# A change to a kernel

A Trainium2 kernel in raw Bass for eight cores. Each change is traced through the code before it is run; then its result is given, and at the end why.

## The inputs

From the reference program:

~~~python
D_MODEL = 1024
BATCH = 4
SEQ = 4096
DEPTH = 1
DEC_BATCH = 16
DEC_SEQ = 16
PAST_LEN = 2048
CHUNK = 64
D_MIX = D_MODEL
D_POOL = D_MIX // 2
D_CONV = D_MIX - D_POOL
POOL_WINDOWS = (2, 4, 8, 16)
N_POOL_GROUPS = len(POOL_WINDOWS)
POOL_GROUP = D_POOL // N_POOL_GROUPS
POOL_STATE = max(POOL_WINDOWS) - 1
N_CONV_HEADS = 8
CONV_WIDTH = 3
CONV_STATE = CONV_WIDTH - 1
D_IN = D_POOL + 3 * D_CONV
N_MEM = 256
N_XHEADS = 4
XHEAD_DIM = D_MODEL // N_XHEADS
D_FF = 4 * D_MODEL
EPS = 1e-6
kernel_name = 'hybrid_pool_conv_stream_encoder_step'
def setup_inputs(seed: int = 0) -> dict:
    key = jax.random.key(seed)
    ks = iter(jax.random.split(key, 40))
    def nrm(shape, scale):
        return jax.random.normal(next(ks), shape, jnp.float32) * scale
    def gain(shape):
        return 1.0 + nrm(shape, 0.05)
    L = DEPTH
    return {
        'x_prompt': nrm((BATCH, SEQ, D_MODEL), 1.0),
        'x_sample': nrm((DEC_BATCH, DEC_SEQ, D_MODEL), 1.0),
        'state_pool': nrm((L, DEC_BATCH, POOL_STATE, D_POOL), 1.0),
        'state_conv': nrm((L, DEC_BATCH, CONV_STATE, D_CONV), 1.0),
        'cache_mem_k': nrm((L, DEC_BATCH, N_MEM, N_XHEADS, XHEAD_DIM), 1.0),
        'cache_mem_v': nrm((L, DEC_BATCH, N_MEM, N_XHEADS, XHEAD_DIM), 1.0),
        'mem_prompt': nrm((BATCH, N_MEM, D_MODEL), 1.0),
        'g_mix_pre': gain((L, D_MODEL)),
        'w_in': nrm((L, D_MODEL, D_IN), D_MODEL ** -0.5),
        'w_pool': nrm((L, N_POOL_GROUPS, POOL_GROUP, POOL_GROUP), POOL_GROUP ** -0.5),
        'pool_scale': 0.5 + nrm((L, D_POOL), 0.1),
        'w_conv': nrm((L, CONV_WIDTH, D_CONV), CONV_WIDTH ** -0.5),
        'g_pool_out': gain((L, D_POOL)),
        'g_conv_out': gain((L, D_CONV)),
        'w_out': nrm((L, D_MIX, D_MODEL), D_MIX ** -0.5),
        'g_mix_post': gain((L, D_MODEL)),
        'g_mem': gain((L, D_MODEL)),
        'w_k': nrm((L, D_MODEL, N_XHEADS, XHEAD_DIM), D_MODEL ** -0.5),
        'w_v': nrm((L, D_MODEL, N_XHEADS, XHEAD_DIM), D_MODEL ** -0.5),
        'g_x_pre': gain((L, D_MODEL)),
        'w_q': nrm((L, D_MODEL, N_XHEADS, XHEAD_DIM), D_MODEL ** -0.5),
        'w_co': nrm((L, N_XHEADS, XHEAD_DIM, D_MODEL), D_MODEL ** -0.5),
        'g_x_post': gain((L, D_MODEL)),
        'g_ff_pre': gain((L, D_MODEL)),
        'w_up': nrm((L, D_MODEL, D_FF), D_MODEL ** -0.5),
        'w_down': nrm((L, D_FF, D_MODEL), D_FF ** -0.5),
        'g_ff_post': gain((L, D_MODEL)),
    }
~~~

## The kernel

This version passes the check below. Parts that the changes do not touch are left out, as marked.

~~~python
import numpy as np
import concourse.bass as bass
import concourse.mybir as mybir
from concourse.bass_utils import run_bass_kernel_spmd
F32 = mybir.dt.float32
BF16 = mybir.dt.bfloat16
AF = mybir.ActivationFunctionType
ALU = mybir.AluOpType
_ESZ = {F32: 4, BF16: 2, mybir.dt.int32: 4, mybir.dt.uint8: 1}
def _esz(dt):
    return _ESZ[dt]
def ap_rects(ap):
    t = ap.tensor
    name = t.name
    esz = _esz(ap.dtype)
    a = list(ap.ap)
    off = int(ap.offset)
    space = str(t.space)
    if "DRAM" in space.upper() or "HBM" in space.upper():
        lo = off
        hi = off
        for st, cnt in a:
# ... lines 23 to 32 left out
        c0 = off % rowlen
# ... lines 34 to 39 left out
    c0 = off % rowlen
# ... lines 41 to 71 left out
def _ov(r, q):
    return r[0] < q[1] and q[0] < r[1] and r[2] < q[3] and q[2] < r[3]
def _covers(big, small):
    return big[0] <= small[0] and big[1] >= small[1] and big[2] <= small[2] and big[3] >= small[3]
class Op:
    __slots__ = ("eng", "idx", "fn", "is_dma", "deps", "needs_signal", "sigval",
                 "sem", "semval", "name")
    def __init__(self, eng, fn, is_dma, name):
        self.eng = eng
        self.fn = fn
        self.is_dma = is_dma
        self.deps = {}
        self.needs_signal = False
        self.sigval = None
        self.sem = None
        self.semval = None
        self.name = name
# ... lines 89 to 106 left out
    def __init__(self, rect, writer, readers):
        self.rect = rect
        self.writer = writer
        self.readers = readers
class Prog:
    ENGS = ["pe", "act", "dve", "pool", "sp"]
    def __init__(self, nc, n_dma_sems=None):
        self.nc = nc
        self.ops = {e: [] for e in self.ENGS}
        self.state = {}
        self.n_dma_sems = n_dma_sems or {"sp": 20, "pool": 10, "act": 6}
        self.dma_rr = {e: 0 for e in self.ENGS}
        self.dma_last = {}
    def add(self, eng, fn, reads=(), writes=(), dma=False, name=""):
        op = Op(eng, fn, dma, name)
        op.idx = len(self.ops[eng])
        self.ops[eng].append(op)
        rkey = ("dma", id(op)) if dma else eng
        for ap in reads:
            tn, rects = ap_rects(ap)
            recs = self.state.setdefault(tn, [])
            for rect in rects:
                for rec in recs:
                    if _ov(rec.rect, rect):
                        if rec.writer is not None and rec.writer is not op:
                            op.deps.setdefault(rec.writer, "raw")
                            if op.deps[rec.writer] != "raw":
                                op.deps[rec.writer] = "raw"
                        rec.readers = [q for q in rec.readers if q[0] != rkey or not _covers(rect, q[1])]
                        rec.readers.append((rkey, rect, op))
        for ap in writes:
            tn, rects = ap_rects(ap)
            recs = self.state.setdefault(tn, [])
            for rect in rects:
                keep = []
                for rec in recs:
                    if _ov(rec.rect, rect):
                        if rec.writer is not None and rec.writer is not op:
                            op.deps.setdefault(rec.writer, "war")
                        for _, rr, rd in rec.readers:
                            if rd is not op and _ov(rr, rect):
                                op.deps.setdefault(rd, "war")
                        for piece in _minus(rec.rect, rect):
                            keep.append(Rec(piece, rec.writer, [q for q in rec.readers if _ov(q[1], piece)]))
                        continue
                    keep.append(rec)
                keep.append(Rec(rect, op, []))
                recs[:] = keep
        if dma:
            n = self.n_dma_sems[eng]
            slot = self.dma_rr[eng] % n
            self.dma_rr[eng] += 1
            prev = self.dma_last.get((eng, slot))
            op.sem = (eng, slot)
            op.semval = 16 if prev is None else prev.semval + 16
            if prev is not None:
                op.deps.setdefault(prev, "war")
            self.dma_last[(eng, slot)] = op
        return op
    def emit(self, final_wait_eng="sp"):
# ... lines 167 to 191 left out
        for e in ("pe", "act", "dve", "pool"):
            esem[e] = stack.enter_context(nc.semaphore("s_" + e))
        dsem = {}
        for e, n in self.n_dma_sems.items():
            for s in range(n):
                if (e, s) in self.dma_last:
                    dsem[(e, s)] = stack.enter_context(nc.semaphore("d_%s_%d" % (e, s)))
# ... lines 199 to 229 left out
            def _(eng):
                run("pe", eng)
            @block.scalar
            def _(eng):
                run("act", eng)
            @block.vector
            def _(eng):
                run("dve", eng)
            @block.gpsimd
            def _(eng):
                run("pool", eng)
            @block.sync
            def _(eng):
                run("sp", eng)
        stack.close()
    def stats(self):
        return {e: len(self.ops[e]) for e in self.ENGS}
NCORES = 8
D = 1024
TP = 2048
EPS = 1e-6
RING = 6
XH = 16
NB = 8
XW = 16 + NB * 128 + 32
MW = NB * 128 + 32
UW = 16 + NB * 128 + 64
VW = 2 + NB * 128 + 36
U_TILES = [[(0, 272), (272, 528), (528, 784), (784, 1072)], [(16, 528), (528, 1040)]]
A_TILES = [[(14, 368), (368, 720), (720, 1072)], [(16, 528), (528, 1040)]]
P_TILES = [[(0, 528), (528, 1072)], [(16, 528), (528, 1040)]]
P_AT = [(12, 16), (4, 8)]
MAP_AT = [[[(1, 8), (1, 9), (1, 10), (1, 11)], [(2, 3), (2, 5), (2, 7), (2, 9)], [(2, 11), (3, 0), (3, 2), (3, 4)]],
          [[(1, 4), (1, 5), (1, 6), (1, 7)], [(2, 2), (2, 3), (2, 4), (2, 5)]]]
F_TILES = [[(16, 368), (368, 720), (720, 1072)], [(16, 528), (528, 1040)]]
Q_TILES = [F_TILES[0], [(16, 400), (400, 784), (784, 1040)]]
SMP = "s"
# ... lines 267 to 279 left out
def build_program():
    nc = bass.Bass("TRN2", target_bir_lowering=False)
    P = Prog(nc, n_dma_sems={"sp": 24, "pool": 12, "act": 2})
    def din(name, shape, dt=F32):
        return nc.dram_tensor(name, list(shape), dt, kind="ExternalInput")
    def dout(name, shape, dt=F32):
        return nc.dram_tensor(name, list(shape), dt, kind="ExternalOutput")
# ... lines 287 to 301 left out
    kvsc = nc.dram_tensor("kvsc", [128, 2048], BF16, kind="Internal")
    vwsc = nc.dram_tensor("vwsc", [2, 128, 4096], BF16, kind="Internal")
    def sb(name, shape, dt=F32):
        return nc.alloc_sbuf_tensor(name, list(shape), dt)
    X = sb("X", [128, (NB + 1) * D])
    stg = sb("stg", [128, 2 * D])
    xT = sb("xT", [128, 8 * XW], BF16)
    mg = sb("mg", [128, 9216], BF16)
    un = sb("un", [128, 16896])
    ring = [sb("ring%d" % i, [128, 4096], BF16) for i in range(RING)]
    gp = sb("gp", [128, D])
    xsb = sb("xsb", [128, 2 * D], BF16)
    idf = sb("idf", [128, 128]); idb = sb("idb", [128, 128], BF16)
# ... lines 315 to 319 left out
    st = sb("st", [128, 16 * 8]); ast = sb("ast", [128, 11 * 12])
    psel = sb("psel", [128, 544])
    hu = sb("hu", [128, 64]); hv = sb("hv", [128, 8])
    psum = nc.alloc_psum_tensor("psum", [128, 4096], F32)
    psumb = psum.bitcast(BF16)
    unb = un.bitcast(BF16)
    mgf = mg.bitcast(F32)
    stgb = stg.bitcast(BF16)
    xsbf = xsb.bitcast(F32)
    def uf(off, n):
        return un[:, off // 4: off // 4 + n]
    def ub(off, n):
        return unb[:, off // 2: off // 2 + n]
# ... lines 333 to 336 left out
    def pick(ids):
        i = min(ids, key=lambda k: lru[k])
        lru_n[0] += 1
        lru[i] = lru_n[0]
        return i
    def bank():
        i = pick(bset[0])
        return psum[:, i * 512:(i + 1) * 512]
    def tbank():
        i = pick(tset[0])
        return psum[:, i * 512:(i + 1) * 512], psumb[:, i * 1024:(i + 1) * 1024]
    def pair():
        i = min((0, 2, 4), key=lambda k: max(lru[k], lru[k + 1]))
        lru_n[0] += 1
        lru[i] = lru[i + 1] = lru_n[0]
        return psum[:, i * 512:(i + 2) * 512]
    def mm(out, lhsT, rhs, start, stop):
        P.add("pe", lambda e: e.matmul(out, lhsT=lhsT, rhs=rhs, start=start, stop=stop),
              reads=[lhsT, rhs], writes=[out])
    def tr(out, in_, idn):
        P.add("pe", lambda e: e.transpose(out=out, in_=in_, identity=idn), reads=[in_, idn], writes=[out])
    def act(out, in_, func, scale=1.0, bias=None, accum=None):
        rd = [in_]
        wr = [out]
        kw = {}
        if bias is not None:
            kw["bias"] = bias
            rd.append(bias)
        if not isinstance(scale, float):
            rd.append(scale)
        if accum is not None:
            kw["accum_out"] = accum
            wr.append(accum)
        P.add("act", lambda e: e.activation(out=out, in_=in_, func=func, scale=scale, **kw), reads=rd, writes=wr)
    def tt(out, in0, in1, op):
        P.add("dve", lambda e: e.tensor_tensor(out=out, in0=in0, in1=in1, op=op), reads=[in0, in1], writes=[out])
    def ts(out, in0, s1, op0):
        rd = [in0] + ([] if isinstance(s1, float) else [s1])
        P.add("dve", lambda e: e.tensor_scalar(out=out, in0=in0, scalar1=s1, scalar2=None, op0=op0),
              reads=rd, writes=[out])
    def stt(out, in0, scalar, in1, op0, op1):
        rd = [in0, in1] + ([] if isinstance(scalar, float) else [scalar])
        P.add("dve", lambda e: e.scalar_tensor_tensor(out=out, in0=in0, scalar=scalar, in1=in1, op0=op0, op1=op1),
              reads=rd, writes=[out])
    def vcopy(out, in_):
        P.add("dve", lambda e: e.tensor_copy(out=out, in_=in_), reads=[in_], writes=[out])
    def vrecip(out, in_):
        P.add("dve", lambda e: e.reciprocal(out=out, in_=in_), reads=[in_], writes=[out])
    def vnegmax(out, in_):
        P.add("dve", lambda e: e.tensor_reduce(out=out, in_=in_, axis=mybir.AxisListType.X, op=ALU.max, negate=True),
              reads=[in_], writes=[out])
    def vmemset(ap, v):
        P.add("dve", lambda e: e.memset(ap, v), writes=[ap])
    def dma(q, out, in_, rd=True, wr=True):
        P.add(q, lambda e: e.dma_start(out=out, in_=in_), reads=[in_] if rd else [], writes=[out] if wr else [],
              dma=True)
    now = [0]
    inside = [False]
    order = [0]
    due = []
    def later(n, fn):
        order[0] += 1
        due.append((now[0] + n + (0 if inside[0] else 1), order[0], fn))
    def tick():
        now[0] += 1
        inside[0] = True
        while True:
            ready = [d for d in due if d[0] <= now[0]]
            if not ready:
                break
            d = min(ready, key=lambda r: r[0:2])
            due.remove(d)
            d[2]()
        inside[0] = False
    def drain():
        while due:
            tick()
    seq = _blocks()
    class Stream:
        def __init__(self):
            self.issued = 0
            self.pos = 0
            self.avail = list(range(RING))
            self.slot_of = {}
            self.held = []
        def view(self, i):
            return ring[self.slot_of[i]][:, :].rearrange("p (kc n) -> p kc n", kc=8)
        def load_first(self):
            wn, r, c = seq[0]
            self.slot_of[0] = self.avail.pop(0)
            dst = self.view(0)
            for k in range(2):
                src = wd[wn][r * 1024 + k * 512:r * 1024 + (k + 1) * 512, c * 512:(c + 1) * 512].rearrange(
                    "(kc p) n -> p kc n", p=128)
                d = dst[:, k * 4:(k + 1) * 4, :]
                P.add("pool", lambda e, src=src, d=d: e.dma_start(out=d, in_=src), reads=[halo] if k == 0 else [],
                      writes=[d], dma=True)
            self.issued = 1
            return dst[:, 0:4, :]
        def load(self, after=None):
            while self.issued < len(seq) and self.avail:
                wn, r, c = seq[self.issued]
                self.slot_of[self.issued] = self.avail.pop(0)
                if wn == "vw":
                    dma("pool", ring[self.slot_of[self.issued]][:, :], vwsc[c])
                    self.issued += 1
                    continue
                src = wd[wn][r * 1024:(r + 1) * 1024, c * 512:(c + 1) * 512].rearrange("(kc p) n -> p kc n", p=128)
                dst = self.view(self.issued)
                P.add("pool", lambda e, src=src, dst=dst: e.dma_start(out=dst, in_=src),
                      reads=[] if after is None else [after], writes=[dst], dma=True)
                self.issued += 1
        def next(self):
            i = self.pos
            self.pos += 1
            self.held.append(i)
            return self.view(i)
        def keep(self, k=0):
            return self.slot_of[self.held.pop(k)]
        def give(self, slot):
            self.avail.append(slot)
            self.load()
        def free(self, k=0):
            i = self.held.pop(k)
            self.avail.append(self.slot_of[i])
            self.load()
    stream = Stream()
    def rows(blk):
        return 32 if blk == SMP else 128
    def xcol(blk):
        return 16 + NB * 128 if blk == SMP else 16 + 128 * blk
    def Xs(blk):
        k = NB if blk == SMP else blk
        return X[0:rows(blk), k * D:(k + 1) * D]
    def stat(k, j, r):
        return st[0:r, k * 8 + j:k * 8 + j + 1]
    def skey(blk):
        return NB if blk == SMP else blk
    def rstd(ss, t, o, n):
        act(t, ss, AF.Ln, scale=1.0 / n, bias=epsb[0:t.shape[0], 0:1])
        act(o, t, AF.Exp, scale=-0.5)
    xs_rr = [0]
    def pre_a(Xap, r, key, on_act=False, xs=None, junk=None):
        if xs is None:
            k = xs_rr[0] % 2
            xs_rr[0] += 1
            xs = xsb[0:r, k * D:(k + 1) * D]
        act(xs if junk is None else junk, Xap, AF.Square, accum=stat(key, 3, r))
        rstd(stat(key, 3, r), stat(key, 4, r), stat(key, 5, r), D)
        if on_act:
            act(xs, Xap, AF.Copy, scale=stat(key, 5, r))
        else:
            ts(xs, Xap, stat(key, 5, r), ALU.mult)
        return xs
    def turn_rows(xs, r):
        tb = tbank()[1]
        for c in range(8):
            tr(tb[:, c * 128:c * 128 + r], xs[:, c * 128:(c + 1) * 128], idb[0:r, 0:r])
        return tb
    def pre_b(xs, r, gi, dst3):
        gain_out(turn_rows(xs, r), r, gi, dst3)
    def gain_out(tb, r, gi, dst3):
        src = tb.rearrange("p (c t) -> p c t", c=8)[:, :, 0:r]
        gb = gcs[:, gi * 8:(gi + 1) * 8].unsqueeze(2).to_broadcast([128, 8, r])
        tt(dst3, src, gb, ALU.mult)
    xT3 = xT[:, :].rearrange("p (c t) -> p c t", c=8)
    mg3 = mg[:, 0:8 * MW].rearrange("p (c t) -> p c t", c=8)
    def proj(w, jj, lo, hi):
        out = bank()[:, 0:hi - lo]
        for kc in range(8):
            mm(out, w[:, kc, jj * 128:(jj + 1) * 128], xT3[:, kc, lo:hi], kc == 0, kc == 7)
        return out
    WCO = lambda k, cc: pvt[:, 4 + k * 4 + cc: 5 + k * 4 + cc]
    GCO = lambda cc: pvt[:, 20 + cc:21 + cc]
    def load_gp(n):
        dma("sp", gp[:, :], gd[n][0:1, :].broadcast_to([128, D]), rd=False)
    U_OFF = 0
    V_OFF = 4 * UW * 4
    P_OFF = V_OFF + 4 * VW * 4
    S_OFF = P_OFF + 4 * MW * 2
    SW = [592, 528]
    sA_OFF = S_OFF
    sB_OFF = [sA_OFF + 16 * w for w in SW]
    SQ_OFF = [sB_OFF[g] + 12 * SW[g] for g in range(2)]
    RF_OFF = [o + 3072 for o in SQ_OFF]
# ... lines 522 to 525 left out
    US = lambda g, lo, hi: U3[:, g, 16 + NB * 128:UW].rearrange("p (b c) -> p b c", b=2)[:, :, lo:hi]
    VS = lambda g, lo, hi: V3[:, g, 2 + NB * 128:VW].rearrange("p (b c) -> p b c", b=2)[:, :, lo:hi]
    PEND = 16 + NB * 128
    def b2(ap):
        return ap.rearrange("p (b c) -> p b c", b=2)
    def ev_u(g, ps, lo, hi, on_dve):
        h1 = min(hi, PEND)
        if on_dve:
            vcopy(U3[:, g, lo:h1], ps[:, 0:h1 - lo])
        else:
            act(U3[:, g, lo:h1], ps[:, 0:h1 - lo], AF.Copy)
        if hi > PEND:
            act(US(g, 16, 32), b2(ps[:, PEND - lo:hi - lo]), AF.Copy)
    def ev_C(cc, ps, lo, hi):
        l1 = max(lo, 14)
        h1 = min(hi, PEND)
        act(V3[:, cc, l1 - 14:h1 - 14], ps[:, l1 - lo:h1 - lo], AF.Copy)
        if hi > PEND:
            act(VS(cc, 2, 18), b2(ps[:, PEND - lo:hi - lo]), AF.Copy)
    def ev_h(cc, ps, lo, hi):
        l1 = max(lo, 14)
        h1 = min(hi, PEND)
        v = V3[:, cc, l1 - 14:h1 - 14]
        tt(v, ps[:, l1 - lo:h1 - lo], v, ALU.mult)
        if hi > PEND:
            v = VS(cc, 2, 18)
            tt(v, b2(ps[:, PEND - lo:hi - lo]), v, ALU.mult)
    def pool_ops(grp, lo, hi):
        l1 = max(lo, 16)
        h1 = UW if hi > PEND else hi
        W = h1 - l1 + 16
# ... lines 557 to 562 left out
        def fin(g):
            w = 2 << g
            if grp == 0 and lo == 0:
                tt(cur[g][:, 16:32], cur[g][:, 16:32], invcs[:, g * 16:(g + 1) * 16], ALU.mult)
            stt(PL3[:, g, l1 - 16:p1 - 16], cur[g][:, 16:16 + n], 1.0 / w, U3[:, g, l1:p1], ALU.mult, ALU.subtract)
            if hi > PEND:
                cs = b2(cur[g][:, 16 + n:W])[:, :, 16:32]
                stt(b2(PL3[:, g, NB * 128:MW]), cs, 1.0 / w, US(g, 16, 32), ALU.mult, ALU.subtract)
        return [lambda: tt(sA[:, :, 1:W], u[:, :, 1:W], u[:, :, 0:W - 1], ALU.add),
                lambda: fin(0),
                lambda: tt(sB[:, :, 3:W], sA[:, 1:4, 3:W], sA[:, 1:4, 1:W - 2], ALU.add),
                lambda: fin(1),
                lambda: tt(sA[:, 2:4, 7:W], sB[:, 1:3, 7:W], sB[:, 1:3, 3:W - 4], ALU.add),
                lambda: fin(2),
                lambda: tt(sB[:, 2, 15:W], sA[:, 3, 15:W], sA[:, 3, 7:W - 8], ALU.add),
                lambda: fin(3)]
    nrm_rr = [0]
    rf_rr = [0]
    def norm_fin(grp, sq, n, wmat, cnt, src, scal, dst):
        k = nrm_rr[0] % 2
        o2 = tbank()[0][:, 0:n]
        mm(o2, wmat[:, :], sq, True, True)
        if wmat is ones:
            rf = xsbf[:, 512 * (rf_rr[0] % 2):512 * (rf_rr[0] % 2) + n]
            rf_rr[0] += 1
        else:
            rf = uf(RF_OFF[grp] + 2048 * k, n)
            nrm_rr[0] += 1
        act(rf, o2, AF.Ln, scale=1.0 / cnt, bias=epsb[:, 0:1])
        act(rf, rf, AF.Exp, scale=-0.5)
        later(1, lambda: stt(dst, src, scal, rf, ALU.mult, ALU.mult))
    sq_rr = [0]
    map_rr = [0]
    def sq_slot(grp, n, in_map=False):
        if in_map:
            k = map_rr[0] % 4
            map_rr[0] += 1
            return stgb[:, 512 * k:512 * k + n]
        k = sq_rr[0] % 3
        sq_rr[0] += 1
        return ub(SQ_OFF[grp] + 1024 * k, n)
    def pool_map(grp, g, lo, hi):
        l1 = max(lo, 16) - 16
        h1 = hi - 16
        n = h1 - l1
        out = bank()[:, 0:n]
        mm(out, wpool[:, g * 128:(g + 1) * 128], PL3[:, g, l1:h1], True, True)
        sq = sq_slot(grp, n, True)
        act(sq, out, AF.Square, scale=pvt[:, g:g + 1])
        later(1, lambda: norm_fin(grp, sq, n, ones, 128, out, psg[:, g:g + 1], mg3[:, g, l1:h1]))
    def conv_a(grp, cc):
        act(Z3[:, cc, 0:NB * 128], V3[:, cc, 0:NB * 128], AF.Copy, scale=WCO(0, cc))
        if grp == 0:
            act(b2(Z3[:, cc, NB * 128:MW]), VS(cc, 0, 16), AF.Copy, scale=WCO(0, cc))
    def conv_b(grp, cc, k):
        z = Z3[:, cc, 0:NB * 128]
        stt(z, V3[:, cc, k:k + NB * 128], WCO(k, cc), z, ALU.mult, ALU.add)
        if grp == 0:
            z = b2(Z3[:, cc, NB * 128:MW])
            stt(z, VS(cc, k, k + 16), WCO(k, cc), z, ALU.mult, ALU.add)
    def mix_B(grp, w, cc, lo, hi):
        lo = max(lo, 16)
        n = hi - lo
        ps = proj(w, cc, lo, hi)
        y = Z3[:, cc, lo - 16:hi - 16]
        tt(y, ps, y, ALU.mult)
        sq = sq_slot(grp, n)
        act(sq, y, AF.Square)
        later(2, lambda: norm_fin(grp, sq, n, bd64, 64, y, GCO(cc), mg3[:, 4 + cc, lo - 16:hi - 16]))
    def state_out(grp, src, n, dst):
        ms = stg[0:n, D:D + 512]
        tb = tbank()[0]
        for g in range(4):
            tr(tb[0:n, g * 128:(g + 1) * 128], src(g), idf[:, :])
        vcopy(ms, tb[0:n, :])
        dma("sp", dst, ms, wr=False)
    USs = U3[:, :, 16 + NB * 128:UW].rearrange("p g (b c) -> p g b c", b=2)
    VSs = V3[:, :, 2 + NB * 128:VW].rearrange("p g (b c) -> p g b c", b=2)
    def phase_units(grp, ph):
        nt = len(A_TILES[grp])
        if ph == 0:
            return [(jj, tile) for tile in U_TILES[grp] for jj in range(4)]
        if ph == 1:
            return [(jj, A_TILES[grp][t]) for t in range(nt) for jj in range(4)]
        if ph == 2:
            return [(jj, A_TILES[grp][t]) for jj in range(4) for t in range(nt)]
        if nt == 2:
            return [(jj, A_TILES[grp][t]) for t in range(nt) for jj in range(4)]
        return [(j2 + jj, A_TILES[grp][t]) for j2 in (0, 2) for t in range(nt) for jj in range(2)]
    def stage_A(grp, fill):
        tiles = A_TILES[grp]
        poolq = []
        convq = []
        conv_done = [0] * 4
        maps = {}
# ... lines 658 to 660 left out
        def pool_some(n):
            for _ in range(n):
                if poolq:
                    poolq.pop(0)[1]()
        def conv_some():
            if convq:
                cc, k = convq.pop(0)
                conv_b(grp, cc, k)
                conv_done[cc] += 1
        def conv_start(cc):
            conv_a(grp, cc)
            convq.extend([(cc, 1), (cc, 2)])
        n_all = 0
        for ph in range(4):
            w = stream.next()
            units = phase_units(grp, ph)
            for n, (jj, (lo, hi)) in enumerate(units):
# ... lines 678 to 680 left out
                if ph == 0:
                    ev_u(jj, proj(w, jj, lo, hi), lo, hi, grp == 0 and n in (5, 7, 9, 11))
                elif ph == 1:
                    ev_C(jj, proj(w, jj, lo, hi), lo, hi)
                elif ph == 2:
                    ev_h(jj, proj(w, jj, lo, hi), lo, hi)
                    if (lo, hi) == tiles[-1]:
                        later(1, lambda jj=jj: conv_start(jj))
                else:
                    while conv_done[jj] < 2:
# ... lines 691 to 700 left out
                if grp == 1 or ph == 3 or n % 2 == 1:
                    conv_some()
                if ph == 3 and n == 3:
                    if grp == 0:
                        vt = mgf[:, 4352:4368]
                        vcopy(hv[:, :].rearrange("p (g c) -> p g c", g=4), V3[:, :, NB * 128:NB * 128 + 2])
                        vcopy(vt.rearrange("p (g b c) -> p g b c", g=4, b=2), VSs[:, :, :, 16:18])
                        later(3, lambda vt=vt: state_out(grp, lambda g: vt[:, g * 4:(g + 1) * 4], 4, o_conv_s[:, :]))
                    else:
                        later(3, lambda: state_out(grp, lambda g: V3[:, g, NB * 128:NB * 128 + 2], 2, o_conv_p[:, :]))
                n_all += 1
            if ph == 1:
                while poolq:
                    pool_some(1)
                vcopy(hu[:, :].rearrange("p (g c) -> p g c", g=4), U3[:, :, PEND - 16:PEND])
                if grp == 0:
                    ut = mgf[:, 4224:4352]
                    vcopy(ut.rearrange("p (g b c) -> p g b c", g=4, b=2), USs[:, :, :, 16:32])
                    later(3, lambda ut=ut: state_out(grp, lambda g: ut[:, g * 32:(g + 1) * 32], 32, o_pool_s[:, :]))
                else:
                    later(3, lambda: state_out(grp, lambda g: hu[:, g * 16:(g + 1) * 16], 16, o_pool_p[:, :]))
            stream.free()
        assert not convq and not poolq
    o_rr = [0]
    aq = []
    def weave():
        if aq:
            attn_half(*aq.pop(0))
    def from_mg(blk, kc):
        c0 = xcol(blk) - 16
        return mg3[:, kc, c0:c0 + rows(blk)]
    def from_p(blk, kc):
        if blk == SMP:
            return mgs3[:, kc, :]
        return PT3[blk // 4][:, kc, (blk % 4) * 128:(blk % 4 + 1) * 128]
    def out_block(blk, ws, gi, lhs):
        r = rows(blk)
        c0 = xcol(blk) - 16
        ps = pair()[0:r, :]
        key = skey(blk)
        for h in range(2):
            for kc in range(8):
                mm(ps[:, h * 512:(h + 1) * 512], lhs(blk, kc), ws[h][:, kc, :], kc == 0, kc == 7)
            if h == 0:
                weave()
                tick()
        k = o_rr[0] % 2
        o_rr[0] += 1
        O = stg[0:r, k * D:(k + 1) * D]
        junk = stgb[0:r, k * 2 * D:k * 2 * D + D]
        act(junk, ps, AF.Square, accum=stat(key, 0, r))
        rstd(stat(key, 0, r), stat(key, 1, r), stat(key, 2, r), D)
        stt(O, ps, stat(key, 2, r), gp[0:r, :], ALU.mult, ALU.mult)
        xb = Xs(blk)
        P.add("pool", lambda e: e.tensor_tensor(out=xb, in0=xb, in1=O, op=ALU.add), reads=[xb, O], writes=[xb])
        def p2():
            xs = pre_a(xb, r, key, False, None, junk)
            later(4, lambda: pre_b(xs, r, gi, xT3[:, :, c0 + 16:c0 + 16 + r]))
        later(2, p2)
        weave()
        tick()
    Q_OFF = 0
    PT_OFF = 16896
    PB_OFF = PT_OFF + 16384
    KVP_OFF = PB_OFF + 4096
    KVS_OFF = KVP_OFF + 8192
    MT_OFF = 63488
    qT3 = ub(Q_OFF, 8 * MW).rearrange("p (c t) -> p c t", c=8)
    kT_p = ub(KVP_OFF, 2048)
    kvn = [mg[:, 6144:8192], ub(KVP_OFF + 4096, 2048)]
    vT = mg[:, 4096:6144]
    mgs3 = mg[:, 8448:8704].rearrange("p (c t) -> p c t", c=8)
    kT_s = [ub(KVS_OFF + 4096 * b, 2048) for b in range(2)]
    vS_s = [ub(KVS_OFF + 8192 + 4096 * b, 2048) for b in range(2)]
    ckb = [ub(PT_OFF + 4096 * b, 2048) for b in range(2)]
    KVO = [mgf[:, 0:1024], mgf[:, 1024:2048]]
    mT3 = ub(MT_OFF, 2048).rearrange("p (c t) -> p c t", c=8)
    PT3 = [ub(PT_OFF + 8192 * k, 4096).rearrange("p (c t) -> p c t", c=8) for k in range(2)]
    def q_unit(w, half, jj, lo, hi):
        ps = proj(w, jj, lo, hi)
        act(qT3[:, half * 4 + jj, lo - 16:hi - 16], ps, AF.Copy, scale=0.0625)
    p_rr = [0]
    attn_done = set()
    in_co = [0]
    PTS3 = ub(61952, 256).rearrange("p (c t) -> p c t", c=8)
    def attn_half(key, hp):
# ... lines 787 to 798 left out
            for e2 in range(2):
                j = (hp * 2 + hd) * 2 + e2
                mm(bk[:, hd * 256:(hd + 1) * 256], qT3[:, j, qc:qc + r], kT[:, j * 256:(j + 1) * 256],
                   e2 == 0, e2 == 1)
        vnegmax(nm, bk.rearrange("p (h m) -> p h m", h=2))
        k = p_rr[0] % 4
        p_rr[0] += 1
        pb = ub(PB_OFF + 1024 * k, 512)[0:r, :]
        def s2():
            for h in range(2):
                act(pb[:, h * 256:(h + 1) * 256], bk[:, h * 256:(h + 1) * 256], AF.Exp,
                    bias=nm[:, h:h + 1], accum=den[:, h:h + 1])
            def s3():
                vrecip(rd, den)
                for h in range(2):
                    ph = pb[:, h * 256:(h + 1) * 256]
                    ts(ph, ph, rd[:, h:h + 1], ALU.mult)
                def s4():
                    tb = tbank()[1]
                    for c in range(4):
                        tr(tb[:, c * r:(c + 1) * r], pb[:, c * 128:(c + 1) * 128], idb[0:r, 0:r])
                    vcopy(dst, tb[:, 0:4 * r].rearrange("p (c t) -> p c t", c=4))
                    later(1, lambda: attn_done.add((key, hp)))
                later(1 + in_co[0], s4)
            later(1, s3)
        later(1, s2)
    def pv_sample():
        for s in range(2):
            out = bank()[:, 0:128]
            for j in range(8):
                for mc in range(2):
                    mm(out[:, j * 16:(j + 1) * 16], vS_s[s][:, mc * D + j * 128:mc * D + (j + 1) * 128],
                       PTS3[:, (j // 2) * 2 + mc, 16 * s:16 * s + 16], mc == 0, mc == 1)
            vcopy(mgs3[:, :, 16 * s:16 * s + 16], out.rearrange("p (j t) -> p j t", j=8))
    def ck_unit(i):
        b, mc = i // 2, i % 2
        tb = tbank()[1]
        for j in range(8):
            tr(tb[:, j * 128:(j + 1) * 128], ckb[b][:, mc * D + j * 128:mc * D + (j + 1) * 128], idb[:, :])
        vcopy(kT_s[b].rearrange("p (j m) -> p j m", j=8)[:, :, mc * 128:(mc + 1) * 128],
              tb.rearrange("p (j m) -> p j m", j=8))
    def kv_phase(i, after):
        dstT = (kT_p, vT)[i].rearrange("p (j m) -> p j m", j=8)
        nat = kvn[i]
        n = 0
        for half in range(2):
            w = stream.next()
            for mc in range(2):
                out = bank()
                for kc in range(8):
                    mm(out, mT3[:, kc, mc * 128:(mc + 1) * 128], w[:, kc, :], kc == 0, kc == 7)
                c = mc * D + half * 512
                if mc == 0:
                    vo = KVO[i][:, half * 512:(half + 1) * 512]
                    act(vo, out, AF.Copy)
                    vcopy(nat[:, c:c + 512], vo)
                else:
                    act(nat[:, c:c + 512], out, AF.Copy)
                def turn(half=half, mc=mc, c=c):
                    tb = tbank()[1]
                    for jj in range(4):
                        tr(tb[:, jj * 128:(jj + 1) * 128], nat[:, c + jj * 128:c + (jj + 1) * 128], idb[:, :])
                    vcopy(dstT[:, half * 4:half * 4 + 4, mc * 128:(mc + 1) * 128],
                          tb[:, 0:512].rearrange("p (j m) -> p j m", j=4))
                later(2, turn)
                after(n)
                n += 1
# ... lines 866 to 868 left out
    def vw_phase(wco, vw):
        for hd in range(4):
            for mc in range(2):
                c = hd * 2 + mc
                for h in range(2):
                    out = bank()
                    for e in range(2):
                        j = hd * 2 + e
                        mm(out, vT[:, j * 256 + mc * 128:j * 256 + (mc + 1) * 128], wco[h][:, j, :], e == 0, e == 1)
                    dst = vw[h][:, c, :]
                    if h == 1 and mc == 1:
                        vcopy(dst, out)
                    else:
# ... lines 882 to 884 left out
    def stage_attn(grp):
        tiles = Q_TILES[grp]
        ws = [stream.next(), stream.next()]
        attn_done.clear()
        in_co[0] = 0
        for t, (lo, hi) in enumerate(tiles):
            blks = [b for b in range(NB) if lo < 16 + (b + 1) * 128 <= hi]
            if hi > PEND:
                blks += [NB, NB + 1]
            for hp in range(2):
                for jj in range(4):
                    q_unit(ws[hp], hp, jj, lo, hi)
                    if grp == 0 and t == 0:
                        mem_step(hp * 4 + jj)
                    weave()
                    tick()
                if grp == 1 or t > 0:
                    aq.extend((b, hp) for b in blks)
            if grp == 0 and t == 0:
                kv_phase(0, ck_unit)
                later(2, lambda blks=blks: aq.extend((b, hp) for hp in range(2) for b in blks))
                later(3, lambda: dma("sp", kvsc[:, :], kT_p))
        if grp == 0:
            kept = [stream.keep(), stream.keep()]
# ... lines 909 to 919 left out
        else:
            stream.free()
            stream.free()
            vw = [stream.next(), stream.next()]
        in_co[0] = 1
        for i, b in enumerate((0, 1, 2, SMP, 3, 4, 5, 6, 7) if grp == 0 else range(NB)):
            if grp == 0 and i == 1:
                pv_sample()
            for hp in range(2):
# ... lines 929 to 941 left out
    def up_unit(w, c, jj, lo, hi):
        ps = proj(w, jj, lo, hi)
        h = hid3[:, c * 4 + jj, lo - 16:hi - 16]
        act(h, ps, AF.Relu)
        tt(h, h, h, ALU.mult)
    def stage_up(grp):
        tiles = F_TILES[grp]
        nt = len(tiles)
        w0, w1 = stream.next(), stream.next()
        order = [(c, t) for c in (0, 1) for t in range(nt - 1)] + [(c, nt - 1) for c in (0, 1)]
        for c, t in order:
            for jj in range(4):
                up_unit((w0, w1)[c], c, jj, *tiles[t])
# ... lines 955 to 957 left out
        for c in range(2, 8):
# ... lines 959 to 963 left out
            stream.free()
    def obuf(blk):
        k = skey(blk)
        return mgf[0:rows(blk), k * 512:(k + 1) * 512]
    def stage_down(grp, hook):
        bset[0], tset[0] = list(range(7)), [7]
# ... lines 970 to 973 left out
        for h in range(2):
            ws = [stream.next() for _ in range(4)]
            for si, sub in enumerate(subs):
                bks = {b: bank() for b in sub}
                for q in range(4):
                    for b in sub:
                        r = rows(b)
                        c0 = xcol(b) - 16
                        if b == SMP:
                            for kc in range(8):
                                j = kc % 4
                                mm(bks[b][32 * j:32 * j + 32, :], hid3[:, q * 8 + kc, c0:c0 + r], ws[q][:, kc, :],
                                   q == 0 and kc < 4, q == 3 and kc >= 4)
                            if q == 3:
                                act(smx, bks[b], AF.Copy)
                                later(1, lambda h=h: smp_sum(grp, h))
                        else:
                            for kc in range(8):
                                mm(bks[b], hid3[:, q * 8 + kc, c0:c0 + r], ws[q][:, kc, :],
                                   q == 0 and kc == 0, q == 3 and kc == 7)
                            if q == 3:
                                down_evac(grp, h, b, bks[b])
                        hook(h, n)
                        n += 1
                        tick()
                    if si == 1:
                        stream.free()
        bset[0], tset[0] = list(range(6)), [6, 7]
    smx = psel[:, 32:544]
    def smp_sum(grp, h):
        out = bank()[0:32, :]
        mm(out, psel[:, 0:32], smx, True, True)
        down_evac(grp, h, SMP, out)
    def down_evac(grp, h, b, ps):
        r = rows(b)
        key = skey(b)
        if h == 0:
            O = obuf(b)
            act(O, ps, AF.Square, accum=stat(key, 6, r))
            act(stat(key, 6, r), stat(key, 6, r), AF.Identity, scale=1.0 / D, bias=epsb[0:r, 0:1])
            tt(O, ps, gp[0:r, 0:512], ALU.mult)
            return
        k = o_rr[0] % 2
        o_rr[0] += 1
        O = stg[0:r, k * D:k * D + 512]
        act(O, ps, AF.Square, accum=stat(key, 7, r))
        act(stat(key, 1, r), stat(key, 7, r), AF.Ln, scale=1.0 / D, bias=stat(key, 6, r))
        act(stat(key, 2, r), stat(key, 1, r), AF.Exp, scale=-0.5)
        tt(O, ps, gp[0:r, 512:1024], ALU.mult)
        xb = Xs(b)
        def fin():
            stt(xb[:, 0:512], obuf(b), stat(key, 2, r), xb[:, 0:512], ALU.mult, ALU.add)
            r0 = 0 if b == SMP else (grp * NB + b) * 128
            last = grp == 1 and b == NB - 1
            if last:
                dma("act", yp[r0:r0 + 128, 0:512], xb[:, 0:512], wr=False)
            stt(xb[:, 512:1024], O, stat(key, 2, r), xb[:, 512:1024], ALU.mult, ALU.add)
            if b == SMP:
                dma("sp", ysm[:, :], xb, wr=False)
            elif last:
                dma("sp", yp[r0:r0 + 128, 512:1024], xb[:, 512:1024], wr=False)
            else:
                dma("sp", yp[r0:r0 + 128, :], xb, wr=False)
        fin()
    def xrow(grp, b):
        r0 = (grp * NB + b) * 128
        return xp[r0:r0 + 128, :]
    halo = stg[0:16, 0:D]
    memx = [uf(PT_OFF + 8192, 1024), uf(PT_OFF + 12288, 1024)]
    xs_pro = [ub(P_OFF + 2048 * i, 1024) for i in range(4)]
    xs_mem = [ub(KVP_OFF + 2048 * i, 1024) for i in range(2)]
    stT = mgf[0:32, 0:512]
    scT = mgf[0:4, 512:1024]
    dma("sp", halo, xh[:, :], rd=False)
    first = stream.load_first()
    dma("sp", Xs(0), xrow(0, 0), rd=False)
    dma("sp", idf[:, :], ident[:, :], rd=False)
    dma("sp", gcs[:, :], gcol[:, :], rd=False)
    dma("sp", Xs(1), xrow(0, 1), rd=False)
    P.add("sp", lambda e: e.dma_start(out=Xs(2), in_=xrow(0, 2)), reads=[first], writes=[Xs(2)], dma=True)
    for b in (3, 4):
        dma("sp", Xs(b), xrow(0, b), rd=False)
# ... lines 1056 to 1059 left out
    dma("sp", Xs(SMP), xsm[:, :], rd=False)
    P.add("pool", lambda e: e.dma_start(out=wpool[:, :].rearrange("p (g d) -> p g d", g=4),
                                        in_=w_pool.rearrange("g c d -> c g d")),
          reads=[Xs(3)], writes=[wpool[:, :]], dma=True)
    stream.load(after=Xs(4))
    vmemset(epsb[:, :], EPS)
# ... lines 1066 to 1074 left out
    vcopy(idb[:, :], idf[:, :])
    tt(psel[:, 0:32], idf[:, 0:32], idf[:, 32:64], ALU.add)
    tt(psel[:, 0:32], psel[:, 0:32], idf[:, 64:96], ALU.add)
    tt(psel[:, 0:32], psel[:, 0:32], idf[:, 96:128], ALU.add)
    pre_q = [(halo, 16, 9, 0, xT3[:, :, 0:16])]
    for b in (0, 1, 2, 3, 4, 5, 6, 7, SMP):
        pre_q.append((Xs(b), rows(b), skey(b), 0, xT3[:, :, xcol(b):xcol(b) + rows(b)]))
    pre_xs = [xs_pro[k % 4][0:q[1], :] for k, q in enumerate(pre_q)]
    pre_tb = {}
    def c_a(k):
        xap, r, key, gi, dst = pre_q[k]
        act(pre_xs[k], xap, AF.Square, accum=stat(key, 3, r))
        rstd(stat(key, 3, r), stat(key, 4, r), stat(key, 5, r), D)
    def c_s(k):
        xap, r, key, gi, dst = pre_q[k]
        ts(pre_xs[k], xap, stat(key, 5, r), ALU.mult)
    def c_t(k):
        pre_tb[k] = turn_rows(pre_xs[k], pre_q[k][1])
    def c_g(k):
        xap, r, key, gi, dst = pre_q[k]
        gain_out(pre_tb.pop(k), r, gi, dst)
    warm = ub(S_OFF, 512)
    def c_w(n):
        out = bank()
        for _ in range(n):
            mm(out, ones[:, :], warm, True, True)
    def chain(text):
        for w in text.split():
            {"A": c_a, "S": c_s, "T": c_t, "G": c_g, "W": c_w}[w[0]](int(w[1:]))
    CHAIN = {0: "A3", 2: "A4", 3: "W8 S3 T3 G3 W8 S4 T4 G4 A5 A6 W4", 4: "A7", 5: "S5 T5 S6 G5 A8", 6: "T6 G6", 7: "S7 A9",
             8: "T7 S8 G7", 9: "T8 G8", 10: "S9", 11: "W3 T9 G9 W2"}
    chain("W11 A0 A1 S0 T0 G0 W2 A2 S1 T1 G1 W7 S2 T2 G2 W5")
    def states_in():
        tb = tbank()[0]
        for g in range(4):
            tr(tb[:, g * 32:(g + 1) * 32], stT[:, g * 128:(g + 1) * 128], idf[0:32, 0:32])
            tr(tb[:, 128 + g * 4:132 + g * 4], scT[:, g * 128:(g + 1) * 128], idf[0:4, 0:4])
        vcopy(USs[:, :, :, 0:16], tb[:, 0:128].rearrange("p (g b c) -> p g b c", g=4, b=2))
        vcopy(VSs[:, :, :, 0:2], tb[:, 128:144].rearrange("p (g b c) -> p g b c", g=4, b=2))
    def fill0(phase, n, total):
        if phase == 0:
            chain(CHAIN.get(n, ""))
            if n == 13:
                states_in()
            elif n == 15:
                tt(psg[:, :], pvt[:, 0:4], pvt[:, 16:20], ALU.mult)
        elif phase == 2 and n == 0:
            load_gp("g_mix_post")
    def fill1(phase, n, total):
        if (phase, n) == (2, 0):
            for b in range(NB):
                dma("sp", Xs(b), xrow(1, b), rd=False)
    mem_xs = [None, None]
    def mem_step(u):
        if u in (1, 3):
            mem_xs[u // 2] = pre_a(memx[u // 2], 128, 10 + u // 2, False, xs_mem[u // 2])
        elif u in (5, 6):
            mc = u - 5
            pre_b(mem_xs[mc], 128, 3, mT3[:, :, mc * 128:(mc + 1) * 128])
    def hook0(h, n):
        if h:
            return
        if n == 0:
            for j in range(2):
                dma("sp", stg[:, j * D:(j + 1) * D], xrow(1, j), rd=False)
        j = n // 4
        if j < NB and n % 4 == 1:
            sl = stg[:, (j % 2) * D:(j % 2 + 1) * D]
            xs = pre_a(sl, 128, 12 + j % 2)
            if j + 2 < NB:
                dma("sp", sl, xrow(1, j + 2), rd=False)
            dst = xT3[:, :, xcol(j):xcol(j) + 128]
            P.add("sp", lambda e: e.dma_start(out=dst, in_=xs, transpose=True), reads=[xs], writes=[dst], dma=True)
            later(7, lambda: tt(dst, dst, gcs[:, 0:8].unsqueeze(2).to_broadcast([128, 8, 128]), ALU.mult))
    def cache_loads():
        for mc in range(2):
            dma("sp", memx[mc], mem[mc * 128:(mc + 1) * 128, :], rd=False)
        for b in range(2):
            P.add("pool", lambda e, b=b: e.dma_start(out=ckb[b].rearrange("p (mc n) -> p mc n", mc=2),
                                                     in_=ck[b].rearrange("(mc p) n -> p mc n", p=128)),
                  writes=[ckb[b]], dma=True)
            P.add("pool", lambda e, b=b: e.dma_start(out=vS_s[b].rearrange("p (mc n) -> p mc n", mc=2),
                                                     in_=cv[b].rearrange("(mc p) n -> p mc n", p=128)),
                  writes=[vS_s[b]], dma=True)
    for grp in range(2):
        if grp == 1:
# ... lines 1161 to 1163 left out
        stage_A(grp, fill0 if grp == 0 else fill1)
        later(5, cache_loads if grp == 0 else lambda: dma("sp", kT_p, kvsc[:, :]))
        ws = [stream.next(), stream.next()]
        for b in ([0, 1, 2, 3, SMP, 4, 5, 6, 7] if grp == 0 else range(NB)):
# ... lines 1168 to 1173 left out
        stage_up(grp)
        stage_down(grp, hook0 if grp == 0 else lambda h, n: None)
        if grp == 0:
            load_gp("g_mix_post")
# ... lines 1178 to 1181 left out
_CACHE = {}
def _get_program():
    if "nc" not in _CACHE:
        _CACHE["nc"], _CACHE["P"] = build_program()
    return _CACHE["nc"]
def kernel(x_prompt, x_sample, state_pool, state_conv, cache_mem_k, cache_mem_v, mem_prompt,
# ... lines 1188 to 1209 left out
    for c in range(NCORES):
# ... lines 1211 to 1224 left out
        d["invc"] = np.ascontiguousarray(np.broadcast_to(tab.reshape(1, 64), (128, 64)))
        in_maps.append(d)
    res = run_bass_kernel_spmd(nc, in_maps, core_ids=list(range(NCORES)))
    R = res.results
# ... lines 1229 to 1246 left out
~~~

## The check

Each version is built for the chip and then run in the instruction-level simulator with its race detector on. The run must end, and the outputs must be finite and agree with the reference within bounds. A version can fail by a data race, a semaphore race, a deadlock, NaN or inf, wrong values, a read of memory that it has not written, or a refusal by the build. The simulator fills memory that was never written with NaN and refuses most reads of bytes that still belong to an earlier tile.

## Change 1, to the kernel above

~~~diff
--- before.py
+++ after.py
@@ -733,6 +733,7 @@
         if blk == SMP:
             return mgs3[:, kc, :]
         return PT3[blk // 4][:, kc, (blk % 4) * 128:(blk % 4 + 1) * 128]
+    void = psel.bitcast(BF16)[:, 64:64 + D]
     def out_block(blk, ws, gi, lhs):
         r = rows(blk)
         c0 = xcol(blk) - 16
@@ -744,18 +745,19 @@
             if h == 0:
                 weave()
                 tick()
+        par = o_rr[0] % 2 == 0
         k = o_rr[0] % 2
         o_rr[0] += 1
         O = stg[0:r, k * D:(k + 1) * D]
-        junk = stgb[0:r, k * 2 * D:k * 2 * D + D]
+        junk = void[0:r, :]
         act(junk, ps, AF.Square, accum=stat(key, 0, r))
         rstd(stat(key, 0, r), stat(key, 1, r), stat(key, 2, r), D)
-        stt(O, ps, stat(key, 2, r), gp[0:r, :], ALU.mult, ALU.mult)
+        tt(O, ps, gp[0:r, :], ALU.mult)
         xb = Xs(blk)
-        P.add("pool", lambda e: e.tensor_tensor(out=xb, in0=xb, in1=O, op=ALU.add), reads=[xb, O], writes=[xb])
+        stt(xb, O, stat(key, 2, r), xb, ALU.mult, ALU.add)
         def p2():
-            xs = pre_a(xb, r, key, False, None, junk)
-            later(4, lambda: pre_b(xs, r, gi, xT3[:, :, c0 + 16:c0 + 16 + r]))
+            xs = pre_a(xb, r, key, par, None, junk)
+            later(3, lambda: pre_b(xs, r, gi, xT3[:, :, c0 + 16:c0 + 16 + r]))
         later(2, p2)
         weave()
         tick()
@@ -1009,14 +1011,14 @@
         key = skey(b)
         if h == 0:
             O = obuf(b)
-            act(O, ps, AF.Square, accum=stat(key, 6, r))
+            act(O if grp == 0 else void[0:r, 0:512], ps, AF.Square, accum=stat(key, 6, r))
             act(stat(key, 6, r), stat(key, 6, r), AF.Identity, scale=1.0 / D, bias=epsb[0:r, 0:1])
             tt(O, ps, gp[0:r, 0:512], ALU.mult)
             return
         k = o_rr[0] % 2
         o_rr[0] += 1
         O = stg[0:r, k * D:k * D + 512]
-        act(O, ps, AF.Square, accum=stat(key, 7, r))
+        act(O if grp == 0 else void[0:r, 512:1024], ps, AF.Square, accum=stat(key, 7, r))
         act(stat(key, 1, r), stat(key, 7, r), AF.Ln, scale=1.0 / D, bias=stat(key, 6, r))
         act(stat(key, 2, r), stat(key, 1, r), AF.Exp, scale=-0.5)
         tt(O, ps, gp[0:r, 512:1024], ALU.mult)
~~~

### Trace

1. The hunks, in the diff's order.
- `void = psel.bitcast(BF16)[:, 64:64 + D]`: a new bf16 view of `psel`.
- `par = o_rr[0] % 2 == 0`: a Python flag, taken before `o_rr` advances.
- `junk`: moves from the `stgb` slot to `void[0:r, :]`.
- `stt(O, ps, stat(key, 2, r), gp…)` becomes `tt(O, ps, gp[0:r, :], ALU.mult)`; the operands are two PSUM banks, `gp` and `stg`.
- The GpSimd add of `xb` and `O` becomes a VectorE `stt` into `xb`.
- `p2`: `on_act=par`, and `later(4…)` becomes `later(3…)`.
- `down_evac`: both Square outputs go to halves of `void` when `grp` is 1.

2. Bounds of `void`. `psel` is [128, 544] fp32, so its bf16 view has 1088 columns. The slice 64:1088 is 1024 wide and ends on the last column. In fp32 columns it is 32:544, exactly `smx = psel[:, 32:544]`. The summing matrix `psel[:, 0:32]` is untouched.

3. Can a scratch write destroy `smx` before `smp_sum` reads it? `act(smx, bks[b], AF.Copy)` belongs to SMP, which is in group 0, and `smp_sum` follows at `later(1…)`. In group 0 `down_evac` writes `O if grp == 0`, so `void` is not written there. The `out_block` uses lie before `stage_down`, or in group 1. Nothing ever reads `void` as data. Name and byte handling of a bitcast sits in `ap_rects`, which is partly left out; `un`/`unb` and `stg`/`stgb` already go through that route.

4. ScalarE writes `void` from every block. Are successive writes ordered? Each Square also writes its accumulator, and the next Ln or Identity reads that stat, which `add` records as "raw". The Trainium skill's PSUM page says the ScalarE queue is strict FIFO, so the next `void` write is issued behind that dependent instruction. This closes, provided `emit` (left out) honours same-engine "raw"; `norm_fin` with its Ln then Exp over `rf` needs the same.

5. Arithmetic. Before: X + (ps·rstd)·gp. After: O = ps·gp, then `stt(xb, O, stat(key, 2, r), xb, ALU.mult, ALU.add)` gives O·rstd + X. The values agree up to fp32 rounding. `O`, `xb` and the stat all start at partition 0, so no quadrant mismatch arises. The in-place `xb` has identical input and output patterns. `tt` followed by `stt` over `O` is "raw" on one engine, and `down_evac` already has that shape.

6. Does `on_act` plus `later(3…)` break the two `xsb` slots? Let block n reach its `later(2, p2)` at now = T, outside a tick, so it is due at T+3. With two ticks a block, block n+1's `p2` runs at T+5 and block n+2's at T+7. `pre_b` of n now runs at T+6, before n+2 reuses the slot at T+7. Formerly both fell at T+7 and the order number decided. The gap has grown. On even `o_rr` the writer of `xs` is an ACT Copy with a [P,1] scale, a form `conv_a` also uses. `pre_b` calls only `tbank`, whose banks 6 and 7 are outside the `bset` set at that point, so the choice of `pair()` is not disturbed.

7. Is the `xT3` write one tick earlier too early? Projections that read the old `xT3` were added synchronously before these blocks, and `add` records write-after-read. Any later `q_unit` sees the new columns sooner, which is harmless.

8. What orders the two readers of `ps` in `out_block`? The sequence is `act(junk, ps, AF.Square, accum=stat(key, 0, r))` on ScalarE, Ln and Exp, then `tt(O, ps, gp[0:r, :], ALU.mult)` on VectorE. Formerly the VectorE instruction read `stat(key, 2, r)`, so it waited for Exp, hence for Square. It also wrote `O` over `junk`, a write-after-write on the same slot. Both edges are gone: `tt` reads `ps` and `gp` and writes `O`, while Square now writes `void`.

9. Does `add` supply another edge? For reads it adds only `rec.writer`, here the PE matmuls. It appends to `rec.readers` and never makes one reader wait for another. Square and `tt` therefore both become ready when the last matmul of the pair finishes. Each covers the same 1024 columns in the same two banks, on the same partitions. For block 0, `pair()` yields one of 0/1, 2/3 or 4/5, and both engines begin on its first bank. A stall by ACT or DVE on other work may separate them, but no semaphore does.

10. Does a read beside a read matter? The skill's PSUM page says every pairing of two engines on one bank and quadrant collides, ScalarE read with VectorE read included, and that colliding readers mostly get wrong data. It asks for semaphore guards by bank and quadrant. This is therefore an unordered bank conflict on the chip. Whether the check's detector counts two reads is not shown in the printed code.

11. The same pattern in `down_evac`. With `grp` 1, h = 0, b = 0: `act(… void[0:r, 0:512], ps, AF.Square…)`, then `tt(O, ps, gp[0:r, 0:512]…)`. In group 0 both write `O`, so the write-after-write edge holds `tt` behind Square. In group 1 that edge has vanished. For h = 1 the same holds with `void[0:r, 512:1024]`, where `tt` does not read the stat. All 16 evacuations of group 1 are open.

12. Are there printed sites that already let ACT and DVE read one bank unordered? `attn_half`'s exp takes `bias=nm` from `vnegmax`, so it is ordered. `norm_fin`'s final `stt` reads `rf`, which lies behind the Square. `kv_phase` copies `nat` from `vo` rather than from `out` again. `ev_u` on VectorE is used for n up to 11, where hi ≤ 784, so its second ACT read is not reached. Each printed pair is ordered, and the change is the first to drop that.

13. Weighing. Space, bounds, `smx`, slots and arithmetic close. The remaining fault is the pair of unordered PSUM reads, met first at the first `out_block` of group 0 and again throughout group 1's `stage_down`. The forecast is a PSUM bank conflict under the race detector; the doubt is whether two reads are reported; if they are not, the version would pass.

Verdict before the run: it fails with a data race (chance of passing: 45 in 100).

### Result

The version failed with a data race.

~~~text
PsumBankConflict: PSUM bank conflict (core 0): DVE READ(psum) and the earlier Activation READ(psum) both use PSUM bank 2, partitions 0-31, and nothing orders them: the earlier instruction is Activation instruction #141 and engine DVE is only synchronized with Activation instructions through #138.
Prior Instruction I-5994 : ACT Activation out=[dt.bfloat16@psel_set+64:[[1088, 128], [1, 1024]], dt.float32@st_set:[[128, 128], [1, 1]]] in=[dt.float32@psum_set+1024:[[4096, 128], [1, 1024]], 0, 1, 0] func=ActivationFunctionType.Square  update:S[s_act]++1
Current Instruction I-7689 : DVE TensorTensor out=[dt.float32@stg_set:[[2048, 128], [1, 1024]]] in=[dt.float32@psum_set+1024:[[4096, 128], [1, 1024]], dt.float32@gp_set:[[1024, 128], [1, 1024]]] op=AluOpType.mult  update:S[s_dve]++1
~~~

## Trying a fix

Steps 8 and 9 found it: Activation #141 is the Square reading `psum_set+1024`, and the DVE TensorTensor, synchronized only through #138, is `tt(O, ps, gp[0:r, :], ALU.mult)`. Step 11's two sites need the same edge; Square's accumulator column can supply it.

~~~diff
--- before.py
+++ after.py
@@ -369,6 +369,7 @@
             wr.append(accum)
         P.add("act", lambda e: e.activation(out=out, in_=in_, func=func, scale=scale, **kw), reads=rd, writes=wr)
-    def tt(out, in0, in1, op):
-        P.add("dve", lambda e: e.tensor_tensor(out=out, in0=in0, in1=in1, op=op), reads=[in0, in1], writes=[out])
+    def tt(out, in0, in1, op, after=()):
+        P.add("dve", lambda e: e.tensor_tensor(out=out, in0=in0, in1=in1, op=op), reads=[in0, in1, *after],
+              writes=[out])
     def ts(out, in0, s1, op0):
         rd = [in0] + ([] if isinstance(s1, float) else [s1])
@@ -753,5 +754,5 @@
         act(junk, ps, AF.Square, accum=stat(key, 0, r))
         rstd(stat(key, 0, r), stat(key, 1, r), stat(key, 2, r), D)
-        tt(O, ps, gp[0:r, :], ALU.mult)
+        tt(O, ps, gp[0:r, :], ALU.mult, [stat(key, 0, r)])
         xb = Xs(blk)
         stt(xb, O, stat(key, 2, r), xb, ALU.mult, ALU.add)
@@ -1014,5 +1015,5 @@
             act(O if grp == 0 else void[0:r, 0:512], ps, AF.Square, accum=stat(key, 6, r))
             act(stat(key, 6, r), stat(key, 6, r), AF.Identity, scale=1.0 / D, bias=epsb[0:r, 0:1])
-            tt(O, ps, gp[0:r, 0:512], ALU.mult)
+            tt(O, ps, gp[0:r, 0:512], ALU.mult, [stat(key, 6, r)])
             return
         k = o_rr[0] % 2
@@ -1022,5 +1023,5 @@
         act(stat(key, 1, r), stat(key, 7, r), AF.Ln, scale=1.0 / D, bias=stat(key, 6, r))
         act(stat(key, 2, r), stat(key, 1, r), AF.Exp, scale=-0.5)
-        tt(O, ps, gp[0:r, 512:1024], ALU.mult)
+        tt(O, ps, gp[0:r, 512:1024], ALU.mult, [stat(key, 7, r)])
         xb = Xs(b)
         def fin():
~~~

Each declared read makes `add` record a raw edge from the accumulator's last writer: Square for columns 0 and 7, and for column 6 the Identity, which itself depends on Square. VectorE then waits before touching the bank. No memory or semaphore is added, and later stat writes gain only backward edges, so no cycle arises. The remaining doubt is a conflict hidden by the first stop, perhaps from the earlier `pre_b` or ScalarE's writes into `void`. Chance of passing: 88 in 100.

The patched version passed the check.

The pass confirms that an edge from each Square's accumulator column satisfies the detector; the patched version was not run on a chip. It cures the fault and keeps every part of the change, giving up the overlap of the two bank reads. For h = 0 it orders slightly more than needed, since `tt` also waits for the Identity. No run tested the two `down_evac` lines alone. That a recorded edge becomes a wait rests on lines of `emit` that are left out.

## Why change 1 failed

The deciding rule comes from the message and from the Trainium skill's PSUM page: a ScalarE read and a VectorE read of one bank and quadrant collide, so two readers need an order too. Before the change, the scalar operand and the write of `O` over `junk` gave it in `out_block`, and the write of `O` by both instructions gave it in `down_evac`. A chip would be harmed where the reads overlap in time, with error 1004 and mostly wrong data in the colliding reads (not run).

The trace in hindsight. The forecast before the run was right. Steps 8 and 9 decided it and hold: both lost edges were found, and `add` was seen to order no reader behind another.

Recounted: `psel` has 1088 bf16 columns and `void` ends on the last; group 1 has 8 blocks times 2 halves, 16 evacuations; `ev_u` on VectorE stops at n = 11, hi 784.

The result settles the doubt of steps 10 and 13: the detector does report two reads. It also fixes the reported pair as banks 2 and 3, one of the three that step 9 left open. The sites of step 11 never failed in a run of their own; the patched version orders them together with the first. Its pass also bears on steps 3 and 4, which rested partly on the left-out lines of `ap_rects` and `emit`: it keeps `void` at every place, and no fault shows there.

To carry over. When a change moves a scratch output or drops a scalar operand of an instruction that shares a PSUM bank and quadrant with another engine's read, check whether that overlap or operand was the only edge between the two readers. A tracker that orders readers only behind writers adds none.
